# A change to a kernel

A Trainium2 kernel in Tile. Each change is traced through the code before it is run; then its result is given, and at the end why.

## The inputs

From the reference program:

~~~python
D_MODEL = 2048
BATCH = 1
SEQ = 256
DEPTH = 2
CHUNK = 64
N_LEFT_CHUNKS = 8
BAND = (N_LEFT_CHUNKS + 1) * CHUNK
HEAD_DIM = 64
N_HEADS = D_MODEL // HEAD_DIM
D_FF = 4 * D_MODEL
N_A_LAYERS = DEPTH // 2
N_B_LAYERS = DEPTH - N_A_LAYERS
DECAY_LORA = 96
ICLR_LORA = 96
GATE_LORA = 256
REL_CLIP = 256
RMS_EPS = 1e-6
GN_EPS = 64e-5
kernel_name = "rwkv7_yoco_chunk_band_attn_adaln"
_drawn_inputs = setup_inputs
def setup_inputs(seed: int = 0) -> dict:
    key = jax.random.key(seed)
    ks = iter(jax.random.split(key, 64))
    D = D_MODEL
    nrm = lambda shape, s: jax.random.normal(next(ks), shape, jnp.float32) * s
    nA, nB, L = N_A_LAYERS, N_B_LAYERS, DEPTH
    return {
        "x": nrm((BATCH, SEQ, D), 1.0),
        "c": nrm((BATCH, D), 1.0),
        "w_ada": nrm((L, D, 6 * D), 0.5 * D ** -0.5),
        "b_ada": nrm((L, 6 * D), 0.01),
        "g_mix": 1.0 + nrm((L, D), 0.02),
        "g_mlp": 1.0 + nrm((L, D), 0.02),
        "w_up": nrm((L, D, D_FF), D ** -0.5),
        "w_down": nrm((L, D_FF, D), D_FF ** -0.5),
        "rwkv_mu": jax.random.uniform(next(ks), (nA, 6, D), jnp.float32),
        "rwkv_w_r": nrm((nA, D, D), D ** -0.5),
        "rwkv_w_k": nrm((nA, D, D), D ** -0.5),
        "rwkv_w_v": nrm((nA, D, D), D ** -0.5),
        "rwkv_w_o": nrm((nA, D, D), D ** -0.5),
        "rwkv_w0": -1.0 + nrm((nA, D), 0.5),
        "rwkv_w1": nrm((nA, D, DECAY_LORA), D ** -0.5),
        "rwkv_w2": nrm((nA, DECAY_LORA, D), 0.5 * DECAY_LORA ** -0.5),
        "rwkv_a0": nrm((nA, D), 0.5),
        "rwkv_a1": nrm((nA, D, ICLR_LORA), D ** -0.5),
        "rwkv_a2": nrm((nA, ICLR_LORA, D), 0.5 * ICLR_LORA ** -0.5),
        "rwkv_g1": nrm((nA, D, GATE_LORA), D ** -0.5),
        "rwkv_g2": nrm((nA, GATE_LORA, D), GATE_LORA ** -0.5),
        "rwkv_k_k": 0.85 + nrm((nA, D), 0.05),
        "rwkv_k_a": 1.0 + nrm((nA, D), 0.05),
        "rwkv_r_k": nrm((nA, N_HEADS, HEAD_DIM), 0.1),
        "rwkv_ln_w": 1.0 + nrm((nA, D), 0.02),
        "rwkv_ln_b": nrm((nA, D), 0.01),
        "attn_w_q": nrm((nB, D, D), D ** -0.5),
        "attn_w_o": nrm((nB, D, D), D ** -0.5),
        "attn_rel_bias": nrm((nB, N_HEADS, 2 * REL_CLIP + 1), 0.5),
        "w_ada_kv": nrm((D, 2 * D), 0.5 * D ** -0.5),
        "b_ada_kv": nrm((2 * D,), 0.01),
        "g_kv": 1.0 + nrm((D,), 0.02),
        "w_k_shared": nrm((D, D), D ** -0.5),
        "w_v_shared": nrm((D, D), D ** -0.5),
        "g_final": 1.0 + nrm((D,), 0.02),
    }
def setup_inputs(seed=0):
    import zlib
    import numpy as np
    out = dict(_drawn_inputs(seed))
    spreads = {}
    factors = {'g_mix': 5.607,
     'g_mlp': 8.757,
     'rwkv_k_k': 152.824,
     'rwkv_ln_w': 180.298,
     'rwkv_ln_b': 200.0,
     'b_ada_kv': 8.0,
     'g_kv': 53.864,
     'g_final': 24.487,
     'attn_rel_bias': 17.066}
    for name, (base, spread) in spreads.items():
        noise = np.random.default_rng([zlib.crc32(name.encode()), seed]).standard_normal(out[name].shape)
        drawn = base * np.exp(spread * noise) if base else spread * noise
        out[name] = __import__('jax').numpy.asarray(drawn.astype(out[name].dtype))
    for name, factor in factors.items():
        out[name] = (out[name] * factor).astype(out[name].dtype)
    return out
~~~

## The kernel

This version passes the check below. Parts that the changes do not touch are left out, as marked.

~~~python
import math
from contextlib import ExitStack, nullcontext
from itertools import cycle
import numpy as np
import concourse.bacc as _bacc
import concourse.bass as bass
import concourse.tile as tile
from concourse import mybir
from concourse.bass_utils import run_bass_kernel_spmd
F32 = mybir.dt.float32
F32R = mybir.dt.float32r
AF = mybir.ActivationFunctionType
ALU = mybir.AluOpType
AX = mybir.AxisListType
P = 128
D = 2048
T = 256
KT = D // P
DFF = 8192
NQ = 2
FT = DFF // NQ // P
NPAIR = D // P
C = 64
H = C // 2
RMS_EPS = 1e-6
GN_EPS = 64e-5
SCALED = 12
TE = T + 2
HK = 8
VECS = ["g_mix0", "g_mix1", "g_mlp0", "g_mlp1", "g_kv", "g_final",
        "mu0", "mu1", "mu2", "mu3", "mu4", "mu5",
        "w0", "a0", "k_k", "k_a", "r_k", "ln_w", "ln_b"]
VI = {n: i for i, n in enumerate(VECS)}
def _constants():
    i = np.arange(C)
    parts, at = [], {}
    def put(name, a):
        a = np.asarray(a, np.float32)
        if a.shape[0] == C:
            a = np.concatenate([a, a], 0)
        at[name] = (sum(p.shape[1] for p in parts), a.shape[1])
        parts.append(a)
    put("cols", np.tile(np.array([RMS_EPS, GN_EPS, -0.5, 1.0, 1 / 32], np.float32), (P, 1)))
# ... lines 44 to 48 left out
    for l in range(5):
# ... lines 50 to 52 left out
        put(f"lev{l}", np.tile(-m.T[:H, :H].astype(np.float32), (2, 1)))
    put("eye", np.eye(C))
    put("eye_h", np.tile(np.eye(H), (2, 1)))
# ... lines 56 to 59 left out
    put("reset", np.tile((np.arange(T) % C != 0).astype(np.float32), (P, 1)))
    return np.concatenate(parts, 1), at
CST, CST_AT = _constants()
QS = [slice(H * i, H * i + H) for i in range(4)]
C_RMS, C_GN, C_MHALF, C_ONE, C_32ND = range(5)
class Pair:
    EARLY, INV, LATE = 8, 10, 10
    def __init__(self, body, j, v, tw, ta, tg, e01):
        self.b, self.j, self.v, self.tw, self.ta, self.tg, self.e01 = body, j, v, tw, ta, tg, e01
        A, B = slice(0, C), slice(C, P)
        self.heads = ((0, A, B), (1, B, A))
    def s(self, name="s", bufs=10):
        return self.b.pw.tile([P, T], F32, tag=name, bufs=bufs, name=name)
    def big(self, name, bufs):
        return self.b.pw.tile([P, 4, P], F32, tag=name, bufs=bufs, name=name)
    @staticmethod
    def ch(t):
        return t.rearrange("p (c t) -> p c t", t=C)
    def both(self, o, rhs):
        for c in range(4):
            for half in range(2):
                for i, K, S in self.heads:
                    n = i ^ half
                    self.b.mm(o[i][C * n:C * n + C, c, :], self.bkh[K, c, i ^ n, :], rhs[K, c, :],
                                     start=True, stop=True, tile_position=(C * i, C * n))
    def tiles(self, o, lhsT, rhs, pairs):
        for c in range(4):
            for R, K in pairs:
                self.b.mm(o[QS[K], c, :], lhsT[QS[R], c, :], rhs[QS[R], c, :], start=True, stop=True,
                                        tile_position=(H * R, H * K))
    def parts(self, func, src, scale=1.0, eng=None):
        nc, pw = self.b.nc, self.b.pw
        H, L = (pw.tile([P, T], F32R, tag=n, bufs=2, name=n) for n in ("sH", "sL"))
        nc.scalar.activation(H, src, func, scale=scale)
        if func != AF.Copy:
            t = self.s("pt", 2)
            nc.scalar.activation(t, src, func, scale=scale)
            src = t
        (eng or nc.gpsimd).tensor_tensor(out=L, in0=src, in1=H, op=ALU.subtract)
        return H, L
    def head_sums(self, ps, parts):
        for i, t in enumerate(parts):
            self.b.mm(ps, self.b.bones, t, start=(i == 0), stop=(i == 1))
    def early(self):
        b, nc, j, k, r, v, s, ch = self.b, self.b.nc, self.j, self.k, self.r, self.v, self.s, self.ch
        pw, vec, cst, e01 = b.pw, b.vec, b.cst, self.e01
        lw = pw.tile([96, 2, P], F32, tag="lw", bufs=1, name="lw")
        nc.sync.dma_start(out=lw, in_=b.d["lora2"][j, :96, 0:2])
        z = b.psm()
        b.mm(z[:, 0:T], lw[:, 0, :], self.tw, start=True, stop=True)
        b.mm(z[:, T:2 * T], lw[:, 1, :], self.ta, start=True, stop=True)
        sw, a = s(), s()
        for o, at, b0 in ((sw, 0, "w0"), (a, T, "a0")):
# ... lines 113 to 115 left out
        yield
# ... lines 117 to 122 left out
        pss = b.psm()[:, :T]
        self.head_sums(pss, sq)
        cum = s()
        nc.vector.tensor_tensor_scan(out=cum, data0=cst("reset"), data1=sw, initial=0.0, op0=ALU.mult, op1=ALU.add)
        e0, e1 = e01[:, :, 0:C], e01[:, :, 1:C + 1]
        nc.scalar.activation(e1, ch(cum), AF.Exp, scale=-1.0)
        e2 = s()
        nc.scalar.activation(e2, cum, AF.Exp)
        self.pc = pw.tile([P, 4, 1], F32, tag="pc", bufs=5, name="pc")
        nc.gpsimd.tensor_copy(self.pc, e01[:, :, C:C + 1])
        yield
# ... lines 134 to 141 left out
        nc.gpsimd.tensor_tensor(out=bh, in0=a, in1=e2, op=ALU.mult)
        yield
        nc.vector.scalar_tensor_tensor(out=rr, in0=rr, scalar=-0.5, in1=ss, op0=ALU.mult, op1=ALU.mult)
        nc.vector.scalar_tensor_tensor(out=rs, in0=rr, scalar=1.5, in1=rs, op0=ALU.add, op1=ALU.mult)
        kk = s()
        nc.vector.scalar_tensor_tensor(out=kk, in0=k, scalar=vec("k_k", j), in1=rs, op0=ALU.mult, op1=ALU.mult)
        nc.vector.scalar_tensor_tensor(out=km, in0=km, scalar=1.0, in1=k, op0=ALU.add, op1=ALU.mult)
        yield
        kr = self.kr = self.big("kr", 5)
        nc.vector.tensor_tensor(out=kr[:, :, 0:C], in0=ch(kk), in1=e0, op=ALU.mult)
        bkh = self.bkh = pw.tile([P, 4, 2, C], F32, tag="bkh", bufs=3, name="bkh")
        nc.vector.tensor_tensor(out=bkh[:, :, 1, :], in0=ch(bh), in1=ch(kk), op=ALU.mult)
        nc.vector.tensor_tensor(out=kr[:, :, C:P], in0=ch(r), in1=e1, op=ALU.mult)
        yield
        rkp = self.rkp = pw.tile([P, T], F32, tag="rkp", bufs=3, name="rkp")
# ... lines 157 to 160 left out
        for c in range(4):
            for q in range(4):
                i = 1 - q // 2
                K, h = self.heads[i][1], H * (q % 2)
                b.mm(pd[QS[q], c, :], bkh[K, c, 1, h:h + H], kr[K, c, h:h + C], start=True, stop=True,
                                 tile_position=(C * i, H * q))
        near = pw.tile([P, 4, C], F32, tag="da", bufs=2, name="da")
        nc.scalar.copy(near, pd)
        da, u = near[:, :, 0:H], self.half("u", 5)
        self.da, self.u, self.low = da, u, near[:, :, H:C]
# ... lines 171 to 174 left out
    def half(self, name, bufs):
        return self.b.pw.tile([P, 4, H], F32, tag=name, bufs=bufs, name=name)
    def every(self, name):
        return self.b.cst(name).unsqueeze(1).to_broadcast([P, 4, H])
    def turned(self, src):
        t = self.half("tt", 2)
        self.b.nc.vector.transpose(out=t.rearrange("p c t -> p (c t)"), in_=src.rearrange("p c t -> p (c t)"))
        return t
    def wide(self):
        return self.b.pp.tile([P, 4, P], F32, tag="gr", bufs=1, name="gr")
    def block(self):
        return next(self.b.blocks)
    def chain(self):
        return next(self.b.chains)
    def pair_of_banks(self):
        return [t.rearrange("p c k -> p (c k)").rearrange("p (e k) -> p e k", k=C)
                for t in (self.wide(), self.b.psm().rearrange("p (c k) -> p c k", c=4))]
    def invert(self):
# ... lines 193 to 197 left out
        for l in range(1, 6):
            xs = half("xs", 2)
            pi = self.block()
            if l < 5:
                al = half("al", 3)
                nc.gpsimd.tensor_tensor(out=al, in0=da, in1=every(f"lev{l}"), op=ALU.mult)
                self.tiles(pi, al, tt_, [(i, i) for i in range(4)])
                nc.vector.tensor_tensor(out=xs, in0=pi, in1=every("eye_h"), op=ALU.add)
            else:
                for c in range(4):
                    for R, K in down:
                        b.mm(pi[QS[K], c, :], self.low[QS[R], c, :], tt_[QS[R], c, :], start=True,
                                         stop=True, tile_position=(H * R, H * K))
                for i, K in enumerate(QS):
                    if i % 2:
# ... lines 213 to 216 left out
            if l < 5:
                self.tiles(pi, xs, u, [(i, i) for i in range(4)])
                tt_ = turned(pi)
                u = half("u", 5)
                nc.scalar.copy(u, pi)
            else:
                self.tiles(pi, u, xs, up)
                for K in QS[1::2]:
                    nc.scalar.copy(uf[K, :, 0:H], pi[K])
            yield
    def late(self):
        b, nc, j, s, ch, v, cst = self.b, self.b.nc, self.j, self.s, self.ch, self.v, self.b.cst
        kr, u, pc, heads = self.kr, self.u, self.pc, self.heads
        pw, pp = b.pw, b.pp
        X = pw.tile([P, 2, 4, 3, C], F32, tag="X", bufs=2, name="X")
# ... lines 232 to 234 left out
        for i in range(2):
            nc.vector.tensor_tensor(out=X[:, i, :, 0:2, :].rearrange("p c a t -> p c (a t)"), in0=pg[i], in1=ui,
                                    op=ALU.mult)
        G = pw.tile([P, 2, 4, C], F32, tag="G", bufs=2, name="G")
        pt = self.chain()
        for c in range(4):
            for i, K, S in heads:
                b.mm(pt[K, c, :], ch(v)[K, c, :], cst("cen")[K], start=True, stop=True)
        for i, K, S in heads:
            nc.scalar.copy(G[K, i], pt[K])
        dg = pw.tile([P, 4, C], F32, tag="dg", bufs=1, name="dg")
        nc.gpsimd.tensor_tensor(out=dg, in0=cst("eye").unsqueeze(1).to_broadcast([P, 4, C]),
                                in1=pc.to_broadcast([P, 4, C]), op=ALU.mult)
        bn = self.parts(AF.Copy, self.rkp)
        yield
        pa = self.chain()
        for c in range(4):
            for i, K, S in heads:
                b.mm(pa[S, c, :], X[K, i, c, 0, :], G[K, i, c, :], start=True, stop=True)
        for i, K, S in heads:
            nc.scalar.copy(G[S, i], pa[S])
        pt = self.pair_of_banks()
        self.both(pt, dg)
        for c in (1, 2):
            for i, K, S in heads:
                b.mm(pt[i][S, 3 + c, :], kr[K, c, 0:C], cst("eye")[K], start=True, stop=True)
        kT = pw.tile([P, 2, C], F32, tag="kT", bufs=1, name="kT")
        for i, K, S in heads:
            nc.scalar.copy(X[:, i, :, 2, :], pt[i][:, 0:4, :])
            nc.scalar.copy(kT[S], pt[i][S, 4:6, :])
        pbn = pp.tile([P, 2, T], F32, tag="py", bufs=1, name="py")[:, 1, :]
        self.head_sums(pbn, bn)
        nc.vector.tensor_tensor(out=v, in0=pbn, in1=v, op=ALU.mult)
        yield
        pr = self.pair_of_banks()
        for n in range(4):
            for m in range(2):
                for i, K, S in heads:
                    O = S if m == 0 else K
                    b.mm(pr[m][O, n, :], u[S, n, :], X[S, i, n, 1 + m, :], start=True, stop=True,
                                     tile_position=(S.start, O.start))
# ... lines 276 to 279 left out
        Z = pw.tile([P, 3, C], F32, tag="Z", bufs=1, name="Z")
        M = pw.tile([P, 2, C], F32, tag="M", bufs=1, name="M")
        def state(c, ps):
            if c:
                for i, K, S in heads:
                    b.mm(ps[K, 0, :], M[K, c - 1, :], Z[K, c - 1, :], start=True, stop=False)
            for i, K, S in heads:
                b.mm(ps[K, 0, :], X[:, i, c, 2, :], G[:, i, c, :], start=c == 0, stop=True)
            nc.scalar.copy(Z[:, c, :], ps[:, 0, :])
        ps = self.chain()
        for c in (1, 2):
            for i, K, S in heads:
                b.mm(ps[K, c, :], kT[S, c - 1, :], X[S, i, c, 2, :], start=True, stop=True)
        state(0, ps)
        nc.vector.tensor_tensor(out=M, in0=ps[:, 1:3, :], in1=dg[:, 1:3, :], op=ALU.add)
        yield
        state(1, self.chain())
        yield
        state(2, self.chain())
        yield
        pa = self.chain()
        for c in (1, 2, 3):
            for i, K, S in heads:
                b.mm(pa[S, c, :], X[K, i, c, 0, :], G[K, i, c, :], start=c == 1, stop=False)
        for c in (1, 2, 3):
            for i, K, S in heads:
                b.mm(pa[S, c, :], kr[K, c, 0:C], Z[K, c - 1, :], start=False, stop=c == 3)
        for i, K, S in heads:
            nc.scalar.copy(G[S, i, 1:4], pa[S, 1:4])
        yield
        lg = pw.tile([P, 2, P], F32, tag="lg", bufs=1, name="lg")
        nc.sync.dma_start(out=lg, in_=b.d["lora2"][j, :, 2:4])
        pyt = pp.tile([P, 2, T], F32, tag="py", bufs=1, name="py")
        py = pyt[:, 0, :]
# ... lines 314 to 316 left out
        for c in range(4):
            for i, K, S in heads:
                b.mm(ch(py)[K, c, :], G[:, i, c, :], X[:, i, c, 1, :], start=False, stop=c == 3)
        sq = self.parts(AF.Square, py, eng=nc.vector)
        yield
        var, pg = pyt[:, 1, :], pyt[:, 1, :]
        self.head_sums(var, sq)
        rg = s("sl", 3)
# ... lines 325 to 330 left out
        nc.vector.scalar_tensor_tensor(out=rg, in0=v, scalar=b.vec("ln_b", j), in1=rg, op0=ALU.add, op1=ALU.add)
        nc.vector.tensor_tensor(out=v, in0=pg, in1=rg, op=ALU.mult)
        yield
class Body:
    RAW_BUFS = 3
    MLP_RING = 6
    ATT_RING = 3
    W_BUFS = 3
    SLOTS = 5
    _INV = (("invert", 1), ("invert", 0))
    ORDER = ((*_INV, ("late", 1), ("late", 0), ("early", 0)),) * 3 + ((*_INV, ("early", 0), ("late", 0), ("late", 1)),) * 2
    DRAIN_STEPS = (10, 7, 7, 8, 8)
    ADA_SLOTS = (0, 1, 2, 3, 4)
    ADA_DRAIN = ((0, 1, 2, 3, 4),) * 3 + ((0, 1, 2, 3, 4, 4),) * 2
    def __init__(self, ctx, tc, d):
        self.tc, self.nc, self.d, self.ctx = tc, tc.nc, d, ctx
    def cst(self, name, rows=slice(None)):
        o, n = CST_AT[name]
        return self.csts[rows, o:o + n]
    def col(self, i, rows=slice(None)):
        o, _ = CST_AT["cols"]
        return self.csts[rows, o + i:o + i + 1]
    def vec(self, name, kt=None):
        i = VI[name]
        return self.vecs[:, i, :] if kt is None else self.vecs[:, i, kt:kt + 1]
    def raw(self, src, shape=None, ring=None):
        pool, tag, bufs = ring or self.raw_ring()
        t = pool.tile([P, HK * P], F32, tag=tag, bufs=bufs, name=tag)
        if shape is not None:
            t = t.rearrange("p (a b) -> p a b", a=shape)
        self.nc.sync.dma_start(out=t, in_=src)
        return t
    def raw_ring(self):
        self.nraw += 1
        if self.wx is not None and self.nraw % 2:
            return self.wx, "rawx", self.RAW_BUFS
        return self.wp, "raw", self.RAW_BUFS
    def halves(self, raw, lo=0):
        nc = self.nc
        H = self.wp.tile([P, HK, P], F32R, tag="wH", bufs=self.W_BUFS, name="wH")
        L = self.wp.tile([P, HK, P], F32R, tag="wL", bufs=self.W_BUFS, name="wL")
        Hf, Lf = (t.rearrange("p a b -> p (a b)")[:, lo:] for t in (H, L))
        raw = raw[:, lo:]
        nc.scalar.copy(Hf, raw)
        self.nhalf += 1
        eng = nc.gpsimd if self.pool_every and self.nhalf % self.pool_every == 0 else nc.vector
        eng.tensor_tensor(out=Lf, in0=raw, in1=Hf, op=ALU.subtract)
        return H, L
    def weight_part(self, src, lo, hi):
        half, at = lo // HK * HK * P, lo % HK * P
        pool, tag, bufs = self.raw_ring()
        t = pool.tile([P, HK * P], F32, tag=tag, bufs=bufs, name=tag)
        n = at if hi == KT else 0
        self.nc.sync.dma_start(out=t[:, n:], in_=src[:, half + n:half + HK * P])
        return [self.halves(t, n)] * (KT // HK)
    def weight(self, src):
        return [self.halves(self.raw(src[:, i * HK * P:(i + 1) * HK * P])) for i in range(KT // HK)]
    def proj(self, ps, w, a, kts=(0, KT), first=True, last=True):
        nc = self.nc
        for kt in range(*kts):
            H, L = w[kt // HK]
            i = kt % HK
            nc.tensor.matmul(ps, H[:, i, :], a(kt)[:, 0, :], start=(first and kt == 0), stop=False)
            nc.tensor.matmul(ps, H[:, i, :], a(kt)[:, 1, :], start=False, stop=False)
            ins = nc.tensor.matmul(ps, L[:, i, :], a(kt)[:, 0, :], start=False, stop=(last and kt == KT - 1))
        return ins.ins
    def proj2(self, ps, w, a, kts=(0, KT), first=True, last=True):
        nc = self.nc
        for kt in range(*kts):
            H, L = w[kt // HK]
            i = kt % HK
            nc.tensor.matmul(ps, H[:, i, :], a(kt), start=(first and kt == 0), stop=False)
            ins = nc.tensor.matmul(ps[:, 0, :], L[:, i, :], a(kt)[:, 0, :], start=False,
                                   stop=(last and kt == KT - 1))
        return ins.ins
    def new_hl(self):
        return self.hp.tile([P, KT, 2, TE], F32R, tag="aHL", bufs=2, name="aHL")
    def ada_src(self, layer, part):
        if layer == "kv":
            at, w = 2 * 96 + 16 * part, self.d["w_ada_kv"]
        else:
            at, w = 96 * layer + 16 * part, self.d["w_ada"][layer]
        return w[:, part * D:(part + 1) * D], self.bada[:, at:at + KT]
    def ada_work(self, layer, part):
# ... lines 415 to 418 left out
        for half in range(KT // HK):
            self.fin(HK)
            acc = self.wp.tile([P, n_], F32, tag="acc", bufs=1, name="acc")
# ... lines 422 to 433 left out
    def ada_sum(self, acc, dst, half, bias):
        nc = self.nc
        ps = self.psm()[:, :HK]
        for n in range(HK):
            for g in range(0, P, 32):
                self.mm(ps[g:g + 32, n:n + 1], acc[:, n * P + g:n * P + g + 32], self.col(C_ONE),
                                 start=True, stop=True, tile_position=(0, g))
            if n == HK - 1:
                o = slice(half * HK, (half + 1) * HK)
                nc.vector.tensor_tensor(out=dst[:, o], in0=ps, in1=bias[:, o], op=ALU.add)
            yield
    def fin(self, n):
        for _ in range(n):
            next(self.fins, None)
    def ada_all(self):
        for layer, part in [(0, 2), (0, 4), (0, 3), (0, 5), ("kv", 1), ("kv", 0),
                            (1, 1), (1, 0), (1, 2), (1, 4), (1, 3), (1, 5)]:
            yield from self.ada_work(layer, part)
            self.ada_done.add((layer, part))
    def mark(self):
        dve = self.nc.vector.engine
        self.after = next(i for i in reversed(self.nc.cur_bb.bb.instructions) if i.engine == dve)
    def ada(self, n=1):
        with self.tc.issue_after(self.after) if self.after is not None else nullcontext():
            for _ in range(n):
                next(self.adas, None)
    def mm(self, *args, **kw):
        with self.tc.issue_after(self.last_pe()) if self.pinned else nullcontext():
            self.nc.tensor.matmul(*args, **kw)
    def last_pe(self):
        pe = self.nc.tensor.engine
        return next(i for i in reversed(self.nc.cur_bb.bb.instructions) if i.engine == pe)
    def ada_need(self, *keys):
        while not all(k in self.ada_done for k in keys):
            next(self.adas, None)
        self.fin(HK)
    def gain(self, g, key):
        t = self.gains[g] = self.gp.tile([P, KT], F32, name=f"gain_{g}")
        self.nc.vector.scalar_tensor_tensor(out=t, in0=self.mods[key], scalar=1.0, in1=self.vec(g),
                                            op0=ALU.add, op1=ALU.mult)
        return t
    def ss_reset(self):
        self.ss = self.np.tile([P, T], F32, tag="ss", bufs=1, name="ss")
    def ss_add(self, x, n, eng=None):
        nc = self.nc
        if n == 0:
            nc.scalar.activation(self.ss, x, AF.Square)
        else:
            sq = self.scr[:, n % 2, :]
            nc.scalar.activation(sq, x, AF.Square)
            if eng == "apart":
                self.apart = sq
                return
            (eng or nc.gpsimd).tensor_tensor(out=self.ss, in0=self.ss, in1=sq, op=ALU.add)
    def rstd(self, ps=None):
# ... lines 489 to 497 left out
        y = self.np.tile([P, T], F32, tag="rstd", bufs=1, name="rstd")
# ... lines 499 to 504 left out
    def scaled(self, hl, n, x, gain):
        nc = self.nc
        H, L = hl[:, n, 0, 0:T], hl[:, n, 1, 0:T]
        g = gain[:, n:n + 1]
        nc.scalar.activation(H, x, AF.Copy, scale=g)
        nc.vector.scalar_tensor_tensor(out=L, in0=x, scalar=g, in1=H, op0=ALU.mult, op1=ALU.subtract)
    def normed(self, hl, g, rstd, gain, sh):
        nc = self.nc
        ns = range(4 * g, 4 * g + 4)
        t = self.scr
        nc.vector.tensor_tensor(out=t, in0=self.x[:, 4 * g:4 * g + 4, :],
                                in1=rstd.unsqueeze(1).to_broadcast([P, 4, T]), op=ALU.mult)
        for i, n in enumerate(ns):
            for o in (hl[:, n, 0, 0:T], t[:, i, :]):
                nc.scalar.activation(o, t[:, i, :], AF.Identity, scale=gain[:, n:n + 1], bias=sh[:, n:n + 1])
        nc.vector.tensor_tensor(out=hl[:, 4 * g:4 * g + 4, 1, 0:T], in0=t, in1=hl[:, 4 * g:4 * g + 4, 0, 0:T],
                                op=ALU.subtract)
    def shift_col(self, hl, sh):
        nc = self.nc
        H, L = hl[:, :, 0, :], hl[:, :, 1, :]
        s = sh.unsqueeze(2).to_broadcast([P, KT, TE - T])
        nc.scalar.copy(H[:, :, T:TE], s)
        nc.vector.tensor_tensor(out=L[:, :, T:TE], in0=s, in1=H[:, :, T:TE], op=ALU.subtract)
    def split(self, hl, n, src, eng=None):
        nc = self.nc
        H, L = hl[:, n, 0, 0:T], hl[:, n, 1, 0:T]
        nc.scalar.copy(H, src)
        (eng or nc.vector).tensor_tensor(out=L, in0=src, in1=H, op=ALU.subtract)
    def run(self):
        nc, tc, d = self.nc, self.tc, self.d
        ctx = self.ctx
        gp = self.gp = ctx.enter_context(tc.tile_pool(name="gp", bufs=1))
        self.wp = ctx.enter_context(tc.tile_pool(name="wp", bufs=2))
        nc.scalar.preload_act_table_set("natural_log_exp_and_others")
        self.hp = ctx.enter_context(tc.tile_pool(name="hp", bufs=2))
        self.csts = gp.tile([P, CST.shape[1]], F32, name="csts")
        self.vecs = gp.tile([P, len(VECS), KT], F32, name="vecs")
        self.bada = gp.tile([P, 2 * 96 + 32], F32, name="bada")
        self.ct = gp.tile([P, KT], F32, name="ct")
        nc.scalar.dma_start(out=self.ct, in_=d["c"])
        self.mods, self.gains = {}, {}
        for layer in (0, 1, "kv"):
            for part in range(2 if layer == "kv" else 6):
                self.mods[(layer, part)] = gp.tile([P, KT], F32, name=f"mod_{layer}_{part}")
        self.nhalf, self.pool_every = 0, 0
        self.nraw, self.wx, self.pinned = 0, None, False
        self.after = self.apart = None
# ... lines 552 to 556 left out
        with ExitStack() as st:
            self.np = st.enter_context(tc.tile_pool(name="npl", bufs=1, side="right", reuse_waits="tile"))
            xp = st.enter_context(tc.tile_pool(name="xp", bufs=1, side="right", reuse_waits="tile"))
            self.wx = st.enter_context(tc.tile_pool(name="wx1", bufs=1, side="right", reuse_waits="tile"))
            self.scr = self.np.tile([P, 4, T], F32, name="scr")
            self.x = xp.tile([P, KT, T], F32, name="x")
# ... lines 563 to 568 left out
            with ExitStack() as s2:
                pp = s2.enter_context(tc.tile_pool(name="ps_m0", bufs=2, space=bass.MemoryType.PSUM, reuse_waits="tile"))
                self.psm = lambda: pp.tile([P, 512], F32, tag="m", bufs=2, name="m")
                hkv = self.mlp(s2, pp, 0, hl, (0, 3), "g_kv", ("kv", 1), ("kv", 0))
            with ExitStack() as s2:
                pp = s2.enter_context(tc.tile_pool(name="ps_at", bufs=2, space=bass.MemoryType.PSUM, reuse_waits="tile"))
                self.psm = lambda: pp.tile([P, 512], F32, tag="m", bufs=1, name="m")
# ... lines 576 to 578 left out
            with ExitStack() as s2:
                pp = s2.enter_context(tc.tile_pool(name="ps_m1", bufs=2, space=bass.MemoryType.PSUM, reuse_waits="tile"))
                self.psm = lambda: pp.tile([P, 512], F32, tag="m", bufs=2, name="m")
# ... lines 582 to 587 left out
    def layer_a(self, st, sp):
        nc, tc, d = self.nc, self.tc, self.d
        pa = st.enter_context(tc.tile_pool(name="pa", bufs=1))
        v = pa.tile([P, KT, T], F32, name="v")
        tw = pa.tile([96, T], F32, name="tw")
        ta = pa.tile([96, T], F32, name="ta")
        tg = pa.tile([P, 2, T], F32, name="tg")
        with ExitStack() as s1:
            pp = s1.enter_context(tc.tile_pool(name="ps_a", bufs=2, space=bass.MemoryType.PSUM))
            self.psm = lambda: pp.tile([P, 512], F32, tag="m", bufs=1, name="m")
            s2 = s1.enter_context(ExitStack())
            ph = s2.enter_context(tc.tile_pool(name="ph", bufs=1))
            self.wx = s2.enter_context(tc.tile_pool(name="wx0", bufs=1))
            s3 = s2.enter_context(ExitStack())
            pb = self.np = s3.enter_context(tc.tile_pool(name="pb", bufs=1))
            self.scr = pb.tile([P, 4, T], F32, name="scr")
            h = ph.tile([P, KT, T + 1], F32, name="h")
# ... lines 605 to 610 left out
            crep = pb.tile([P, KT, 32], F32, name="crep")
            nc.vector.tensor_copy(crep, self.ct.unsqueeze(2).to_broadcast([P, KT, 32]))
            nc.vector.memset(h[:, :, 0:1], 0.0)
            gain = self.gp.tile([P, KT], F32, name="gain_g_mix0")
            def ada_load(m):
                raws = {}
                for part in (1, 0):
                    for a in range(KT // HK):
                        raw = raws[part, a] = pb.tile([P, HK, P], F32, tag="rawa", bufs=6, name="rawa")
                        nc.sync.dma_start(out=raw, in_=d["w_ada0"][m, part, a])
                return raws
            def ada_products(m):
                raws = ada_load(m) if m else raws0
                ps = self.psm().rearrange("p (i n) -> p i n", i=4)
                for part in (1, 0):
                    for kt in range(KT):
                        g = 32 * (kt % 4)
                        nc.tensor.matmul(ps[g:g + 32, part, :], crep[:, kt, :], raws[part, kt // HK][:, kt % HK, :],
                                         start=(part == 1 and kt < 4), stop=(part == 0 and kt >= KT - 4),
                                         tile_position=(0, g))
                t = pb.tile([P, 2, P], F32, tag="adat", bufs=1, name="adat")
                nc.scalar.copy(t, ps[:, 0:2, :])
                return ps[:, 2, :], t
# ... lines 634 to 647 left out
            pss = pp.tile([P, 2, T], F32, tag="t", bufs=1, name="t")[:, 0, :]
# ... lines 649 to 657 left out
            def diff(n):
                xx = ph.tile([P, T], F32, tag="xx", bufs=2, name="xx")
                (nc.gpsimd if n > 1 else nc.vector).tensor_tensor(out=xx, in0=h[:, n, 0:T], in1=h[:, n, 1:T + 1],
                                                                  op=ALU.subtract)
                return xx
            def behind():
                return tc.issue_after(self.last_pe())
            def mixed(m, n, xx):
                t = ph.tile([P, T], F32, tag="mix", bufs=4, name="mix")
                nc.vector.scalar_tensor_tensor(out=t, in0=xx, scalar=self.vec(f"mu{m}", n),
                                               in1=h[:, n, 1:T + 1], op0=ALU.mult, op1=ALU.add)
                return t
            xv, xk = self.new_hl(), self.new_hl()
            pv = [pp.tile([P, 2, T], F32, tag=f"v{i}", bufs=1, name=f"v{i}") for i in range(4)]
            pl = [pp.tile([P, 2, T], F32, tag=f"l{i}", bufs=1, name=f"l{i}") for i in range(2)]
            def v_part_weight(n):
                return self.halves(self.raw(d["w_v"][n // 4, n % 4])) if n < KT else None
            def v_part(g, i, tag="t"):
                H, L = self.v_next
                ps = pp.tile([P, 2, T], F32, tag=tag, bufs=1, name="t")
# ... lines 678 to 690 left out
            for n in range(KT):
                lw = pb.tile([P, 448], F32, tag="lw1", bufs=3, name="lw1")
# ... lines 693 to 706 left out
                H, L = self.halves(raw)
# ... lines 708 to 751 left out
        with ExitStack() as s1:
            pw = self.pw = s1.enter_context(tc.tile_pool(name="pw", bufs=1, reuse_waits="tile"))
            pp = self.pp = sp.enter_context(tc.tile_pool(name="ps_b", bufs=1, space=bass.MemoryType.PSUM,
                                                         reuse_waits="tile"))
            si = ExitStack()
            pi = si.enter_context(tc.tile_pool(name="ps_i", bufs=1, space=bass.MemoryType.PSUM, reuse_waits="tile"))
            iv = pi.tile([P, 4, 4, C // 2], F32, name="iv")
            chn = pp.tile([P, 2, 4, C], F32, name="chn")
            self.blocks = cycle(iv[:, i] for i in range(4))
            self.chains = cycle(chn[:, i] for i in range(2))
            self.psm = lambda: pp.tile([P, 512], F32, tag="ms", bufs=2, name="ms")
            e01 = [pw.tile([P, 4, C + 1], F32, name=f"e01_{i}") for i in range(2)]
            self.bones = pw.tile([P, P], F32R, name="bones")
            self.uf = [pw.tile([P, 4, C], F32, name=f"uf_{i}") for i in range(2)]
# ... lines 766 to 770 left out
            def proj_steps(pr):
                for dst, hl in (("k", xk), ("r", xr)):
# ... lines 773 to 776 left out
                    ps = pp.tile([P, 2, T], F32, tag="pj", bufs=2, name="pj")
                    for kt in range(KT):
# ... lines 779 to 783 left out
                        if kt == KT - 1:
                            t = pw.tile([P, T], F32, tag=dst, bufs=2, name=dst)
# ... lines 786 to 789 left out
            def out_steps():
# ... lines 791 to 793 left out
                for n, lo, hi in todo + [(n, 0, HK) for n in range(4, 8)]:
                    if n % 2 == 0 and lo == 0:
                        if n == 4:
                            si.close()
                            ps = sp.enter_context(tc.tile_pool(name="ps_o", bufs=1, space=bass.MemoryType.PSUM,
                                                               reuse_waits="tile")).tile([P, 2 * T], F32, name="o")
                        else:
                            tag = "gr" if n > 4 else "pj"
                            ps = pp.tile([P, 2 * T], F32, tag=tag, bufs=1 + (tag == "pj"), name="o")
# ... lines 803 to 816 left out
            for p in range(NPAIR + span - 1):
# ... lines 818 to 833 left out
                for slot in range(self.SLOTS):
                    order = sorted(live, key=lambda g: self.ORDER[slot].index(g[3]))
                    for gens in (order, [dense]):
                        with nullcontext() if gens is order else tc.issue_after(self.last_pe()):
                            for g in gens:
                                while g[2] * self.SLOTS < g[1] * (slot + 1):
                                    next(g[0], None)
                                    g[2] += 1
                        if gens is order:
                            self.mark()
                            if slot == 3:
                                self.fin(HK)
# ... lines 846 to 852 left out
    def out_proj(self, pp, wname, hl, gate, g, sc, sh, begun=()):
# ... lines 854 to 858 left out
        for n0 in range(0, KT, 2):
            sums = []
            self.mark()
            for n in (n0, n0 + 1):
# ... lines 863 to 869 left out
                else:
                    ps = pp.tile([P, 2, T], F32, tag="pj", bufs=2, name="pj")
# ... lines 872 to 885 left out
    def mlp(self, st, pp, layer, hl, up_sh, g, sc, sh):
        nc, tc, d = self.nc, self.tc, self.d
        hp = st.enter_context(tc.tile_pool(name=f"hid{layer}", bufs=1, reuse_waits="tile"))
# ... lines 889 to 891 left out
        for q in range(NQ):
            hid = []
            for f in range(FT):
# ... lines 895 to 897 left out
                ps = pp.tile([P, 2, T], F32, tag="pj", bufs=3, name="pj")
                t = hp.tile([P, T], F32, tag="t", bufs=2, name="t")
# ... lines 900 to 912 left out
                if f < FT - KT:
                    h = hp.tile([P, 2, T], F32R, tag="hHL", bufs=FT - KT + 1, name="hHL")
# ... lines 915 to 934 left out
            for n in range(KT):
                self.mark()
                ps = pp.tile([P, 2, T], F32, tag="pj", bufs=3, name="pj")
# ... lines 938 to 960 left out
    def ada_tick(self, i, n, of):
        self.ada((i + 1) * n // of - i * n // of)
    def attention(self, st, pp, hkv):
        nc, tc, d = self.nc, self.tc, self.d
        pk = st.enter_context(tc.tile_pool(name="pat", bufs=1, reuse_waits="tile"))
        self.ada_ring = (pk, "rawt", self.ATT_RING)
        ks = pk.tile([P, KT, T], F32, name="ks")
        vt = pk.tile([P, KT, 2, P], F32, name="vt")
        full = self.new_hl()
        def project(wsrc, hl, dst, ada, between=()):
            between = iter(between)
            self.mark()
            w = self.weight(wsrc)
            ps = pp.tile([P, 2, T], F32, tag="pj", bufs=2, name="pj")
            for kt in range(0, KT, 4):
                ins = self.proj2(ps, w, lambda kt: hl[:, kt, :, 0:T], (kt, kt + 4))
                with tc.issue_after(ins):
                    next(between, lambda: None)()
            nc.scalar.copy(dst, ps[:, 0, :])
            nc.vector.tensor_tensor(out=dst, in0=ps[:, 1, :], in1=dst, op=ALU.add)
            self.ada(ada)
        self.ada_need((1, 1), (1, 0))
        gain = self.gain("g_mix1", (1, 1))
        for j in range(KT):
            if j < SCALED:
                self.mark()
                w = self.weight(d["w_k_shared"][j])
                ps = pp.tile([P, 2, T], F32, tag="pj", bufs=2, name="pj").rearrange("p i t -> p (i t)")
# ... lines 989 to 991 left out
                b = pk.tile([P, 1], F32, tag="b", bufs=2, name="b")
# ... lines 993 to 1005 left out
        def token_major(j, t):
            pt = self.psm().rearrange("p (a b) -> p a b", b=P)
            for tt in range(2):
                nc.tensor.transpose(pt[:, tt, :], t[:, tt * P:(tt + 1) * P], self.cst("ident"))
            nc.scalar.copy(vt[:, j, :, :], pt[:, 0:2, :])
        none = lambda: None
        turn = none
        for j in range(KT):
            t = pk.tile([P, T], F32, tag="q", bufs=3, name="vf")
# ... lines 1015 to 1020 left out
        def scores(j, q):
            out = []
            for hd in range(2):
                K = slice(C * hd, C * hd + C)
                bias = pk.tile([P, 384], F32, tag="bias", bufs=3, name="bias")
# ... lines 1026 to 1028 left out
                S = pp.tile([P, 512], F32, tag="S", bufs=2, name="S")
                nc.tensor.matmul(S[:, 0:P], q[K, 0:P], ks[K, j, 0:P], start=True, stop=True)
                nc.tensor.matmul(S[:, P:384], q[K, P:T], ks[K, j, :], start=True, stop=True)
                s = pk.tile([P, 384], F32, tag="s", bufs=4, name="s")
                nc.vector.scalar_tensor_tensor(out=s, in0=S[:, 0:384], scalar=C ** -0.5, in1=bias,
                                               op0=ALU.mult, op1=ALU.add)
                m = pk.tile([P, 4], F32, tag="mx", bufs=4, name="mx")
# ... lines 1036 to 1044 left out
        def weighted(j, probs):
            po = pp.tile([P, T], F32, tag="po", bufs=1, name="po")
            sTs = []
            for s in probs:
                pT = pp.tile([P, 512], F32, tag="pT", bufs=2, name="pT")
                for i in range(3):
                    nc.tensor.transpose(pT[:, i * P:(i + 1) * P], s[:, i * P:(i + 1) * P], self.cst("ident"))
                sT = pk.tile([P, 384], F32, tag="sT", bufs=2, name="sT")
# ... lines 1053 to 1055 left out
            for hd, sT in enumerate(sTs):
                K = slice(C * hd, C * hd + C)
# ... lines 1058 to 1062 left out
        for j in range(KT + 2):
            before = last
            last = weighted(j - 2, probs.pop(j - 2)) if j >= 2 else iter(())
            def score():
                if 0 < j <= KT:
                    probs[j - 1] = scores(j - 1, qs.pop(j - 1))
            rest, step = (lambda: next(before, None)), (lambda: next(last, None))
            if j < KT:
                qs[j] = pk.tile([P, T], F32, tag="q", bufs=3, name="q")
# ... lines 1072 to 1077 left out
def _cols(a):
    return np.ascontiguousarray(np.asarray(a).reshape(-1, KT, P).transpose(2, 0, 1))
def _pack(w):
    w = np.asarray(w)
    kb, nb = w.shape[0] // D, w.shape[1] // P
    w = w.reshape(kb, KT, P, nb, P).transpose(0, 3, 2, 1, 4)
    return np.ascontiguousarray(w).reshape(kb * nb, P, D)
# ... lines 1085 to 1126 left out
def build(arrays):
    nc = _bacc.Bacc("TRN2", target_bir_lowering=False, num_devices=1)
    d = {n: nc.dram_tensor(n, a.shape, F32, kind="ExternalInput").ap() for n, a in arrays.items()}
    d["out"] = nc.dram_tensor("out", (P, KT, T), F32, kind="ExternalOutput").ap()
    with tile.TileContext(nc) as tc, ExitStack() as ctx:
        Body(ctx, tc, d).run()
    if not nc.is_finalized():
        nc.finalize()
    return nc
def kernel(**inputs):
    arrays = _arrange(**inputs)
    nc = build(arrays)
    r = run_bass_kernel_spmd(nc, [arrays], core_ids=[0])
    out = np.asarray(r.results[0]["out"])
    return out.transpose(1, 0, 2).reshape(D, T).T[None].copy()
~~~

## The check

Each version is built for the chip and then run in the instruction-level simulator with its race detector on. The run must end, and the outputs must be finite and agree with the reference within bounds. A version can fail by a data race, a semaphore race, a deadlock, NaN or inf, wrong values, a read of memory that it has not written, or a refusal by the build. The simulator fills memory that was never written with NaN and refuses most reads of bytes that still belong to an earlier tile. Tile gives a tile its slot at its first write; tiles of one tag take their slots in the order in which the code first writes them, while other ready work may be reordered; a deadlock over slots is found when the kernel is built. The race detector takes semaphore waits and drains, with what follows from them, as order. Queue order serves between TensorE's matmuls and transposes, except in the row-tile case below; on another engine it does not order a compute instruction's write after an earlier compute instruction's read, whatever the distance. It also counts as data races, when nothing orders them, two engines on one PSUM bank and 32-partition quadrant, reads included; two matmuls from different row tiles of one tiling mode into one bank and quadrant; and two Pool instructions in which different Q7 cores both read or both write the same 16 partitions, the cores being counted from each operand's start partition. A wait on an engine's compute instruction covers its earlier compute instructions. Most reads of SBUF or PSUM bytes last written under another tensor's name are refused, padding included.

## Change 1, to the kernel above

~~~diff
--- before.py
+++ after.py
@@ -81,7 +81,7 @@
                 for i, K, S in self.heads:
                     n = i ^ half
                     self.b.mm(o[i][C * n:C * n + C, c, :], self.bkh[K, c, i ^ n, :], rhs[K, c, :],
-                                     start=True, stop=True, tile_position=(C * i, C * n))
+                              start=True, stop=True, tile_position=(C * i, C * n))
     def tiles(self, o, lhsT, rhs, pairs):
         for c in range(4):
             for R, K in pairs:
@@ -108,12 +108,14 @@
         z = b.psm()
         b.mm(z[:, 0:T], lw[:, 0, :], self.tw, start=True, stop=True)
         b.mm(z[:, T:2 * T], lw[:, 1, :], self.ta, start=True, stop=True)
+        yield
         sw, a = s(), s()
         for o, at, b0 in ((sw, 0, "w0"), (a, T, "a0")):
             nc.vector.tensor_scalar(out=o, in0=z[:, at:at + T], scalar1=vec(b0, j), scalar2=-80.0,
                                     op0=ALU.add, op1=ALU.max)
             nc.scalar.activation(o, o, AF.Exp, scale=-1.0)
         yield
+        yield
         sq = self.parts(AF.Square, k, vec("k_k", j))
         for o in (sw, a):
             nc.scalar.activation(o, o, AF.Ln, bias=b.col(C_ONE))
@@ -122,6 +124,7 @@
         yield
         pss = b.psm()[:, :T]
         self.head_sums(pss, sq)
+        yield
         cum = s()
         nc.vector.tensor_tensor_scan(out=cum, data0=cst("reset"), data1=sw, initial=0.0, op0=ALU.mult, op1=ALU.add)
         e0, e1 = e01[:, :, 0:C], e01[:, :, 1:C + 1]
@@ -130,6 +133,7 @@
         nc.scalar.activation(e2, cum, AF.Exp)
         self.pc = pw.tile([P, 4, 1], F32, tag="pc", bufs=5, name="pc")
         nc.gpsimd.tensor_copy(self.pc, e01[:, :, C:C + 1])
+        yield
         yield
         rs, ss, rr = s(), s(), s()
         nc.vector.tensor_scalar(out=ss, in0=pss, scalar1=1e-24, scalar2=None, op0=ALU.max)
@@ -141,17 +145,20 @@
         bh = s()
         nc.gpsimd.tensor_tensor(out=bh, in0=a, in1=e2, op=ALU.mult)
         yield
+        yield
         nc.vector.scalar_tensor_tensor(out=rr, in0=rr, scalar=-0.5, in1=ss, op0=ALU.mult, op1=ALU.mult)
         nc.vector.scalar_tensor_tensor(out=rs, in0=rr, scalar=1.5, in1=rs, op0=ALU.add, op1=ALU.mult)
         kk = s()
         nc.vector.scalar_tensor_tensor(out=kk, in0=k, scalar=vec("k_k", j), in1=rs, op0=ALU.mult, op1=ALU.mult)
         nc.vector.scalar_tensor_tensor(out=km, in0=km, scalar=1.0, in1=k, op0=ALU.add, op1=ALU.mult)
         yield
+        yield
         kr = self.kr = self.big("kr", 5)
         nc.vector.tensor_tensor(out=kr[:, :, 0:C], in0=ch(kk), in1=e0, op=ALU.mult)
         bkh = self.bkh = pw.tile([P, 4, 2, C], F32, tag="bkh", bufs=3, name="bkh")
         nc.vector.tensor_tensor(out=bkh[:, :, 1, :], in0=ch(bh), in1=ch(kk), op=ALU.mult)
         nc.vector.tensor_tensor(out=kr[:, :, C:P], in0=ch(r), in1=e1, op=ALU.mult)
+        yield
         yield
         rkp = self.rkp = pw.tile([P, T], F32, tag="rkp", bufs=3, name="rkp")
         nc.vector.scalar_tensor_tensor(out=rkp, in0=r, scalar=vec("r_k", j), in1=km, op0=ALU.mult, op1=ALU.mult)
@@ -164,6 +171,7 @@
                 K, h = self.heads[i][1], H * (q % 2)
                 b.mm(pd[QS[q], c, :], bkh[K, c, 1, h:h + H], kr[K, c, h:h + C], start=True, stop=True,
                                  tile_position=(C * i, H * q))
+        yield
         near = pw.tile([P, 4, C], F32, tag="da", bufs=2, name="da")
         nc.scalar.copy(near, pd)
         da, u = near[:, :, 0:H], self.half("u", 5)
@@ -197,17 +205,19 @@
         down, up = ((0, 1), (2, 3)), ((1, 1), (3, 3))
         for l in range(1, 6):
             xs = half("xs", 2)
-            pi = self.block()
+            pi = self.block() if l < 5 else self.wide()[:, :, 0:H]
             if l < 5:
                 al = half("al", 3)
                 nc.gpsimd.tensor_tensor(out=al, in0=da, in1=every(f"lev{l}"), op=ALU.mult)
                 self.tiles(pi, al, tt_, [(i, i) for i in range(4)])
+                yield
                 nc.vector.tensor_tensor(out=xs, in0=pi, in1=every("eye_h"), op=ALU.add)
             else:
                 for c in range(4):
                     for R, K in down:
                         b.mm(pi[QS[K], c, :], self.low[QS[R], c, :], tt_[QS[R], c, :], start=True,
                                          stop=True, tile_position=(H * R, H * K))
+                yield
                 for i, K in enumerate(QS):
                     if i % 2:
                         nc.scalar.mul(xs[K], pi[K], -1.0)
@@ -216,11 +226,13 @@
             pi = self.block()
             if l < 5:
                 self.tiles(pi, xs, u, [(i, i) for i in range(4)])
+                yield
                 tt_ = turned(pi)
                 u = half("u", 5)
                 nc.scalar.copy(u, pi)
             else:
                 self.tiles(pi, u, xs, up)
+                yield
                 for K in QS[1::2]:
                     nc.scalar.copy(uf[K, :, 0:H], pi[K])
             yield
@@ -232,14 +244,15 @@
         ui = cst("ui").unsqueeze(1).to_broadcast([P, 4, P])
         pg = [self.wide(), b.psm().rearrange("p (c k) -> p c k", c=4)]
         self.both(pg, kr)
+        pt = self.chain()
+        for c in range(4):
+            for i, K, S in heads:
+                b.mm(pt[K, c, :], ch(v)[K, c, :], cst("cen")[K], start=True, stop=True)
+        yield
         for i in range(2):
             nc.vector.tensor_tensor(out=X[:, i, :, 0:2, :].rearrange("p c a t -> p c (a t)"), in0=pg[i], in1=ui,
                                     op=ALU.mult)
         G = pw.tile([P, 2, 4, C], F32, tag="G", bufs=2, name="G")
-        pt = self.chain()
-        for c in range(4):
-            for i, K, S in heads:
-                b.mm(pt[K, c, :], ch(v)[K, c, :], cst("cen")[K], start=True, stop=True)
         for i, K, S in heads:
             nc.scalar.copy(G[K, i], pt[K])
         dg = pw.tile([P, 4, C], F32, tag="dg", bufs=1, name="dg")
@@ -251,19 +264,20 @@
         for c in range(4):
             for i, K, S in heads:
                 b.mm(pa[S, c, :], X[K, i, c, 0, :], G[K, i, c, :], start=True, stop=True)
-        for i, K, S in heads:
-            nc.scalar.copy(G[S, i], pa[S])
         pt = self.pair_of_banks()
         self.both(pt, dg)
         for c in (1, 2):
             for i, K, S in heads:
                 b.mm(pt[i][S, 3 + c, :], kr[K, c, 0:C], cst("eye")[K], start=True, stop=True)
+        pbn = pp.tile([P, 2, T], F32, tag="py", bufs=1, name="py")[:, 1, :]
+        self.head_sums(pbn, bn)
+        yield
+        for i, K, S in heads:
+            nc.scalar.copy(G[S, i], pa[S])
         kT = pw.tile([P, 2, C], F32, tag="kT", bufs=1, name="kT")
         for i, K, S in heads:
             nc.scalar.copy(X[:, i, :, 2, :], pt[i][:, 0:4, :])
             nc.scalar.copy(kT[S], pt[i][S, 4:6, :])
-        pbn = pp.tile([P, 2, T], F32, tag="py", bufs=1, name="py")[:, 1, :]
-        self.head_sums(pbn, bn)
         nc.vector.tensor_tensor(out=v, in0=pbn, in1=v, op=ALU.mult)
         yield
         pr = self.pair_of_banks()
@@ -272,7 +286,8 @@
                 for i, K, S in heads:
                     O = S if m == 0 else K
                     b.mm(pr[m][O, n, :], u[S, n, :], X[S, i, n, 1 + m, :], start=True, stop=True,
-                                     tile_position=(S.start, O.start))
+                         tile_position=(S.start, O.start))
+        yield
         for m in (1, 0):
             for i, K, S in heads:
                 nc.scalar.mul(X[S, i, :, 1 + m, :], pr[m][S if m == 0 else K, 0:4, :], -1.0)
@@ -285,17 +300,18 @@
                     b.mm(ps[K, 0, :], M[K, c - 1, :], Z[K, c - 1, :], start=True, stop=False)
             for i, K, S in heads:
                 b.mm(ps[K, 0, :], X[:, i, c, 2, :], G[:, i, c, :], start=c == 0, stop=True)
+            yield
             nc.scalar.copy(Z[:, c, :], ps[:, 0, :])
         ps = self.chain()
         for c in (1, 2):
             for i, K, S in heads:
                 b.mm(ps[K, c, :], kT[S, c - 1, :], X[S, i, c, 2, :], start=True, stop=True)
-        state(0, ps)
+        yield from state(0, ps)
         nc.vector.tensor_tensor(out=M, in0=ps[:, 1:3, :], in1=dg[:, 1:3, :], op=ALU.add)
         yield
-        state(1, self.chain())
-        yield
-        state(2, self.chain())
+        yield from state(1, self.chain())
+        yield
+        yield from state(2, self.chain())
         yield
         pa = self.chain()
         for c in (1, 2, 3):
@@ -304,6 +320,7 @@
         for c in (1, 2, 3):
             for i, K, S in heads:
                 b.mm(pa[S, c, :], kr[K, c, 0:C], Z[K, c - 1, :], start=False, stop=c == 3)
+        yield
         for i, K, S in heads:
             nc.scalar.copy(G[S, i, 1:4], pa[S, 1:4])
         yield
@@ -317,10 +334,12 @@
         for c in range(4):
             for i, K, S in heads:
                 b.mm(ch(py)[K, c, :], G[:, i, c, :], X[:, i, c, 1, :], start=False, stop=c == 3)
+        yield
         sq = self.parts(AF.Square, py, eng=nc.vector)
         yield
         var, pg = pyt[:, 1, :], pyt[:, 1, :]
         self.head_sums(var, sq)
+        yield
         rg = s("sl", 3)
         nc.scalar.activation(rg, var, AF.Ln, scale=1.0 / C, bias=b.col(C_GN))
         nc.scalar.activation(rg, rg, AF.Exp, scale=-0.5)
@@ -328,6 +347,7 @@
         yield
         for i in range(2):
             b.mm(pg, lg[:, i, :], self.tg[:, i, :], start=(i == 0), stop=(i == 1))
+        yield
         nc.vector.scalar_tensor_tensor(out=rg, in0=v, scalar=b.vec("ln_b", j), in1=rg, op0=ALU.add, op1=ALU.add)
         nc.vector.tensor_tensor(out=v, in0=pg, in1=rg, op=ALU.mult)
         yield
@@ -833,16 +853,20 @@
                 dense = live.pop()
                 for slot in range(self.SLOTS):
                     order = sorted(live, key=lambda g: self.ORDER[slot].index(g[3]))
-                    for gens in (order, [dense]):
-                        with nullcontext() if gens is order else tc.issue_after(self.last_pe()):
-                            for g in gens:
-                                while g[2] * self.SLOTS < g[1] * (slot + 1):
-                                    next(g[0], None)
-                                    g[2] += 1
-                        if gens is order:
-                            self.mark()
-                            if slot == 3:
-                                self.fin(HK)
+                    steps = [range(-(-g[1] * slot // self.SLOTS), -(-g[1] * (slot + 1) // self.SLOTS)) for g in order]
+                    for g, n in zip(order, steps):
+                        if n:
+                            next(g[0])
+                    for g, n in zip(order, steps):
+                        for _ in range(2 * len(n) - 1):
+                            next(g[0])
+                    self.mark()
+                    if slot == 3:
+                        self.fin(HK)
+                    with tc.issue_after(self.last_pe()):
+                        while dense[2] * self.SLOTS < dense[1] * (slot + 1):
+                            next(dense[0], None)
+                            dense[2] += 1
                     self.lazy = True
                     if p >= 2:
                         self.ada(self.ADA_SLOTS.count(slot) if p < NPAIR else self.ADA_DRAIN[p - NPAIR].count(slot))
~~~

### Trace

1. Hunks in diff order.
- `both`: indentation only.
- `early`: extra `yield`s after the `z` matmuls, after `head_sums(pss, sq)`, after the `pd` matmuls, and doubled ones elsewhere. Touches tag "ms" (`z`, `pss`; bufs=2) and `pd`.
- `invert`: the first `pi` at l=5 moves from `block()` (tile `iv`) to `wide()[:, :, 0:H]` (tag "gr", bufs=1). A `yield` follows each matmul group.
- `late`, step 0: `pt = self.chain()` matmuls move above a new `yield`; reads of `pg` ("gr", "ms") and `pt` (`chn`) come after it.
- `late`, step 1: `pbn` matmuls (tag "py", bufs=1) move up; reads of `pa`, `pt`, `pbn` come after a `yield`.
- `late`, rest: `yield` after `pr`, inside `state`, after `pa`, `py`, `var`, `pg`.
- Driver: per slot, one `next` for every generator (pass A), then `2*len(n)-1` more for each in order (pass B).

2. Step counts. `EARLY, INV, LATE = 8, 10, 10`, `SLOTS = 5`. For 10 steps the ranges are 2 per slot: 1 `next` in pass A, 3 in pass B, 20 in all. For 8 steps the ceilings 0, 2, 4, 5, 7, 8 give 2, 2, 1, 2, 1 and 16 calls. `next(g[0])` has no default, so a short generator would raise.
- `early`: the original shows 7 yields in print, the diff adds 8. The total 16 needs one more at lines 171 to 174, which are left out; the original's last `next` could also have ended on exhaustion, so this count is not closed by print.
- `invert`: per level, one yield after the first matmuls, one after the second, one at the loop end, making 3. The constant 10 over 5 levels needs 2 originals per level; the second lies in lines 213 to 216, left out. That gives 4 per level, 20.
- `late`: the original shows 10 yields (after `bn`, `v`, `M`, `state(1)`, `state(2)`, `G[S, i, 1:4]`, `sq`, the one in the diff context before the `lg` matmuls, the last, making 9, plus one in lines 276 to 279). The diff adds 10: steps 0, 1, 2, three in `state`, `pa`, `py`, `var`, `pg`. Total 20.

3. What is open across pass A. Each generator issues the matmuls of its slot's first step (with `g[1] = 10`, the matmuls of step 2·slot), and its readers are traced only after the other generators' pass A. `ORDER` names two inverts, two lates and one early, with `("late", 1)` and `("late", 0)`. Whether the index 0/1 means two pairs at the same step or two halves of a stage is set in lines 818 to 833, left out. `SLOTS * 2 = 10` steps fits either `g[1] = 10` or a half stage with `g[1] = 5`. One pair enters per p (`range(NPAIR + span - 1)`), `kr` has bufs=5 and `u` bufs=5, which is a span of five p's: early, invert 0, invert 1, late 0, late 1. So each entry is a half stage: `g[1] = 5`, one step per slot, 1 `next` in pass A and 1 in pass B. This corrects step 2's per-slot numbers for invert and late; the totals stay 20.

4. Alignment by slot. `late 0` runs steps 0 to 4, `late 1` steps 5 to 9.
- Slot 0: late 1 does `state(2)` (chain); late 0 does `pg` (gr, ms) and `pt` (chain); early takes `z` (ms).
- Slot 1: late 1 `pa` (chain); late 0 `pa` (chain), gr, ms, `pbn` (py); early step 2 takes `pss` (ms).
- Slot 2: late 1 `pyt` (py); late 0 `pr` (gr, ms); early step 4, no matmul.
- Slot 3: late 0 `state(0)` (chain); late 1 `var` in `pyt`; early step 5, then 6.
- Slot 4: late 0 `state(1)`; late 1 `pg` in `pyt`; early step 7, `pd`.
This numbering: 0 pg, 1 pa, 2 pr, 3 state0, 4 state1, 5 state2, 6 pa, 7 py, 8 var, 9 pg.

5. Chains. `chn` has two halves, cycled. At most two are taken in one pass A, so they differ, and both are read in pass B before the next slot. `chn` is 2×4×64×4 = 2048 B, one bank, one tensor; Tile serialises different engines on it. The Trainium skill, "PSUM — Partial Sum Buffer", states that a first matmul clears written-bits over the whole bank and quadrants, data kept. Each group finishes inside its pass A segment, with matmul order on TensorE; `state(c)` issues start and accumulate without a yield between. No group is cut by the new yields.

6. Row tiles on `chn`. In slot 1, late 1's last matmul is head 1, rows 64 to 127, into `pa[A]`; late 0's first is head 0, rows 0 to 63, into `pa[B]`, the second rows 64 to 127 into `pa[A]`: same row tile per quadrant. In slot 0, late 1's `state(2)` writes `ps[K]` from `M[K]` (row tile K) and then full-height `X[:, i]`; late 0's `pt[K]` come from rows K: matching row tile, or another tiling mode. Between them stand `both` matmuls into other banks. No mismatch here.

7. Tag "ms", bufs=2. Slot 0: late 0's and `z`, two live; both read in pass B. Slot 1: late 0's and `pss`. `pss` is read at early step 3, in pass B of slot 1. Slot 2: one. `ada_sum` via `fin(HK)` follows pass B. `pd` comes from lines 157 to 160, left out. No third live tile shows.

8. Tag "py", bufs=1. `pbn` is written and read in slot 1; `pyt` lives slots 2 to 4. No overlap.

9. Tag "gr", bufs=1. Invert steps: 2(l−1) and 2(l−1)+1. The first `pi` of l=5 is step 8, slot 3 of `invert 1`. Late 0 holds "gr" in slots 0 to 2 only, released by pass B reads. Slot 3 is free, and a fresh tile carries its slot wait.

10. Blocks. `iv` is 4×4×32×4 = 2048 B, one bank. Two inverts now issue back to back with no reader between. Diagonal tiles `(i, i)` keep row tile and quadrant equal. The off-diagonal `down` = (0,1), (2,3) would have clashed with invert 0's (1,1), (3,3) in slot 3; the move to "gr" removes that. `up` is diagonal. In slot 4, `pd` uses row tiles `C * i` of another size; if it came from `block()` it would be a different tiling mode, and its source is not printed.

11. Weighing. Counts agree with the constants where printed; slots, chains and row tiles close. The riskiest new adjacency is the `down` matmul beside invert 0's diagonal tiles, closed by `self.wide()[:, :, 0:H]`. Left open are the unprinted yield in `early`, the source of `pd`, and the SBUF rings under the finer interleave. A pass is the likeliest outcome, a PSUM race next.

Verdict before the run: it passes the check (chance of passing: 66 in 100).

### Result

The version passed the check.

## Why change 1 passed

A near version failed with a data race:

~~~text
PsumBankConflict: PSUM bank conflict (core 0): PE WRITE(iv_2487) and the earlier PE WRITE(iv_2487) both use PSUM bank 7, partitions 32-63, and nothing orders them: the earlier instruction is PE instruction #1947 and engine PE is only synchronized with PE instructions through #1931. PSUM collision: two Tensor Engine matmuls from different row tiles (stationary operands at SBUF partitions 0 and 32, tiling mode 32x32) write the same PSUM bank quadrant (partitions 32-63 and 32-63) without ordering. The PE array runs different row tiles of one tiling mode concurrently; on trn2 this is NRT error 1004 (PSUM_COLLISION) at 4 or more fp32 columns per matmul and silently wrong sums at 1-2 columns.
[cut]
~~~

From that version to this one:

~~~diff
--- before.py
+++ after.py
@@ -206,5 +206,5 @@
         for l in range(1, 6):
             xs = half("xs", 2)
-            pi = self.block()
+            pi = self.block() if l < 5 else self.wide()[:, :, 0:H]
             if l < 5:
                 al = half("al", 3)
~~~

The riskiest place is bank `iv` (4×4×32×4 = 2048 B, one bank), from which every `self.block()` is cut. The new driver runs one `next` per generator first, so the matmuls of both inverts are issued back to back with no reader between them. Diagonal pairs `(i, i)` and `up` keep row tile and quadrant equal. `down = ((0, 1), (2, 3))` does not: it writes partitions 32-63 from rows 0-31.

The deciding rule is in the message and agrees with the Trainium skill, "PSUM — Partial Sum Buffer": two matmuls from different row tiles of one tiling mode must not write one bank and quadrant unordered.

The near version kept `pi = self.block()` at l=5. Its message names `iv_2487`, partitions 32-63, and stationary partitions 0 and 32. That is likely `down`'s (0,1) against the other invert's diagonal (1,1).

`self.wide()[:, :, 0:H]` moves `down` into tag "gr", another bank, so of the printed invert writes only diagonal ones remain in `iv`. In the original kernel, `down` also wrote `iv`. There the ScalarE and VectorE reads of `pi` were traced before the next generator's matmuls, and their waits likely ordered the two writes. This version on the chip: not run.

The trace in hindsight. The forecast was right. Step 10 decided it: it named `down` against the diagonal tiles in `iv`, and the move to "gr" that separates them.

Step 2 is false at "the original shows 7 yields in print": six are printed for `early`, so 6 + 8 = 14, and two, not "one more", lie in left-out lines.

Step 3 inferred `g[1] = 5` from `bufs=5` with the driver lines left out. Steps 4 to 10 rest on that guess, which the near message fits. Step 3's "the matmuls of step 2·slot" does not hold for `early`: by step 2's own ceilings its slots begin at steps 0, 2, 4, 5 and 7.

The pass shows, for the checker, that the yield counts, the unprinted source of `pd` and the SBUF rings cause no fault; it does not show what that source is.

To carry over. When a change moves PSUM reads later so that matmuls of separate generators become neighbours, list row tile and output quadrant for each neighbouring write into a shared bank. An off-diagonal tile beside a diagonal one of the same tiling mode that writes the same output quadrant needs another bank or quadrant, a wait or an explicit drain.
